# A change to a kernel

A Trainium2 kernel in Tile for eight cores. Each change is traced through the code before it is run; then its result is given, and at the end why.

## The inputs

From the reference program:

~~~python
D_MODEL = 2048
BATCH = 1
SEQ = 256
DEPTH = 2
N_META = 16
BLOCK = 128
META_PAD = BLOCK - N_META
SB_HEADS = 8
SB_HEAD_DIM = 128
SB_W = SB_HEADS * SB_HEAD_DIM
MLA_HEADS = 8
Q_LORA = 512
KV_LORA = 256
NOPE_DIM = 128
ROPE_DIM = 64
V_DIM = 128
MLA_W = MLA_HEADS * V_DIM
ROPE_THETA = 10000.0
D_FF = 5632
CONV_W = 3
EPS = 1e-6
IN_WIDTHS = (SB_W, SB_W, SB_W, Q_LORA, KV_LORA, ROPE_DIM, D_MODEL, D_MODEL)
D_IN = SB_W * 3 + Q_LORA + KV_LORA + ROPE_DIM + 2 * D_MODEL
kernel_name = "hybrid_stickbreak_mla_convglu"
_drawn_inputs = setup_float32
def setup_float32(seed: int = 0) -> dict:
    key = jax.random.key(0)
    ks = jax.random.split(key, 20)
    f32 = jnp.float32
    def nrm(k, shape, scale):
        return jax.random.normal(k, shape, f32) * scale
    def gain(k, shape):
        return 1.0 + 0.02 * jax.random.normal(k, shape, f32)
    return {
        "x": nrm(ks[0], (BATCH, SEQ, D_MODEL), 1.0),
        "meta_tokens": nrm(ks[1], (N_META, D_MODEL), 1.0),
        "norm_mix": gain(ks[2], (DEPTH, D_MODEL)),
        "w_in": nrm(ks[3], (DEPTH, D_MODEL, D_IN), D_MODEL ** -0.5),
        "q_norm": gain(ks[4], (DEPTH, Q_LORA)),
        "w_uq": nrm(ks[5], (DEPTH, Q_LORA, MLA_HEADS * (NOPE_DIM + ROPE_DIM)), Q_LORA ** -0.5),
        "kv_norm": gain(ks[6], (DEPTH, KV_LORA)),
        "w_ukv": nrm(ks[7], (DEPTH, KV_LORA, MLA_HEADS * (NOPE_DIM + V_DIM)), KV_LORA ** -0.5),
        "w_sb_out": nrm(ks[8], (DEPTH, SB_W, D_MODEL), SB_W ** -0.5),
        "w_mla_out": nrm(ks[9], (DEPTH, MLA_W, D_MODEL), MLA_W ** -0.5),
        "w_o": nrm(ks[10], (DEPTH, D_MODEL, D_MODEL), D_MODEL ** -0.5),
        "norm_ffn": gain(ks[11], (DEPTH, D_MODEL)),
        "w_up": nrm(ks[12], (DEPTH, D_MODEL, 2 * D_FF), D_MODEL ** -0.5),
        "conv_w": nrm(ks[13], (DEPTH, CONV_W, 2 * D_FF), CONV_W ** -0.5),
        "conv_b": nrm(ks[14], (DEPTH, 2 * D_FF), 0.02),
        "w_down": nrm(ks[15], (DEPTH, D_FF, D_MODEL), D_FF ** -0.5),
        "final_norm": gain(ks[16], (D_MODEL,)),
    }
def setup_float32(seed=0):
    import zlib
    import numpy as np
    out = dict(_drawn_inputs(seed))
    spreads = {}
    factors = {'norm_mix': 4.095,
     'q_norm': 8.0,
     'kv_norm': 8.0,
     'norm_ffn': 2.799,
     'conv_b': 2.814,
     'final_norm': 2.895}
    for name, (base, spread) in spreads.items():
        noise = np.random.default_rng([zlib.crc32(name.encode()), seed]).standard_normal(out[name].shape)
        drawn = base * np.exp(spread * noise) if base else spread * noise
        out[name] = __import__('jax').numpy.asarray(drawn.astype(out[name].dtype))
    for name, factor in factors.items():
        out[name] = (out[name] * factor).astype(out[name].dtype)
    return out
def setup_inputs():
    return {k: jnp.asarray(v).astype(jnp.bfloat16) for k, v in setup_float32(0).items()}
~~~

## The kernel

This version passes the check below. Parts that the changes do not touch are left out, as marked.

~~~python
import numpy as np
import ml_dtypes
import concourse.bass as bass
from concourse import mybir
BF = mybir.dt.bfloat16
HF = mybir.dt.float16
F32 = mybir.dt.float32
ACT = mybir.ActivationFunctionType
ALU = mybir.AluOpType
AX = mybir.AxisListType
A8 = ("core_a", "core_b", "hbm")
G8 = [list(range(8))]
EPS = 1e-6
T = 272
META = 16
TT = [(0, 16), (16, 144), (144, 272)]
CHUNKS = [(0, 144), (144, 272)]
FF = 704
NEG = -1e30
def input_shard_spec():
    return {
        "norm_ffn": (None, A8),
        "final_norm": (A8,),
        "w_uq": (None, None, A8),
        "w_ukv": (None, None, A8),
        "w_sb_out": (None, None, A8),
        "w_mla_out": (None, None, A8),
        "w_o": (None, None, A8),
        "w_down": (None, None, A8),
    }
# ... lines 31 to 52 left out
def kernel(tc, ins, outs):
    nc = tc.nc
    V, S, PE, GP, SP = nc.vector, nc.scalar, nc.tensor, nc.gpsimd, nc.sync
# ... lines 56 to 64 left out
    with ExitStack() as es:
        cp = es.enter_context(tc.sbuf_pool(name="cst", bufs=1))
        wp = es.enter_context(tc.sbuf_pool(name="wts", bufs=1))
        ap1 = es.enter_context(tc.sbuf_pool(name="act1", bufs=1))
        wk = es.enter_context(tc.sbuf_pool(name="work", bufs=2))
        pm = es.enter_context(tc.psum_pool(name="pm", bufs=5))
        pz = es.enter_context(tc.psum_pool(name="pz", bufs=3))
        def psum(name, dt=F32, pool=None):
            return (pool or pm).tile([128, 512] if dt == F32 else [128, 1024], dt, name=name, tag="z" if pool is pz else "b")
        SYNC = mybir.DependencyInfo(mybir.DependencyClass.Sync, mybir.DependencyReason.DATA)
        DEPTH = 3
        hist = []
        hold = []
        def ld(out_, in_):
            d = SP.dma_start(out=out_, in_=in_)
            if hold:
                tc.add_manual_dep(d.ins, hold.pop().ins.name, SYNC, reason="load behind an exchange")
            if len(hist) >= DEPTH:
                tc.add_manual_dep(d.ins, hist[-DEPTH].ins.name, SYNC, reason="load depth")
            hist.append(d)
            if small:
                small.pop(0)()
            return d
        small = []
        def tmpf(name, n):
            return wk.tile([128, n], F32, name=name, tag="tf", bufs=6)
        def tmpb(name, n, p=128):
            return wk.tile([p, n], HF, name=name, tag="tbf", bufs=12)
        W = [dict(), dict()]
        cb = cp.tile([128, 768], BF, name="cb")
        S.dma_start(out=cb[:, 0:128], in_=cb_d[:, 0:128])
        gm = cp.tile([16, 128], BF, name="gm")
        SP.dma_start(out=gm[:], in_=ins["norm_mix"][0].rearrange("(a p) -> a p", p=128))
        gl = cp.tile([32, 128], BF, name="gl")
        V.memset(gl[:], 1.0)
        xtok = []
        def load_x(i):
            ts, te = TT[i]
            t_ = wp.tile([128, 8, 256], BF, name=f"xtok{i}", tag=f"wd{i}")
            v_ = t_[0:te - ts].rearrange("p a b -> p (a b)")
            SP.dma_start(out=v_, in_=ins["meta_tokens"][:, :] if i == 0 else ins["x"][0, ts - META:te - META, :])
            xtok.append(v_)
        load_x(0)
        load_x(1)
        def load_gl():
            for l in range(2):
                SP.dma_start(out=gl[16 + 2 * l:18 + 2 * l, :], in_=ins["norm_mix"][l, bass.ds(pid * 256, 256)].rearrange("(a p) -> a p", p=128))
                S.dma_start(out=gl[20 + 2 * l:22 + 2 * l, :], in_=ins["norm_ffn"][l].rearrange("(a p) -> a p", p=128))
                SP.dma_start(out=gl[26 + l:27 + l, 0:64], in_=ins["q_norm"][l:l + 1, bass.ds(pid * 64, 64)])
                SP.dma_start(out=gl[26 + l:27 + l, 64:96], in_=ins["kv_norm"][l:l + 1, bass.ds(pid * 32, 32)])
        ident, perm, dup, ntri, negsb, negml = [cb[:, 128 * i:128 * i + 128] for i in range(6)]
        cf = cp.tile([128, 256], F32, name="cf")
        dupf, ntrif = cf[:, 0:128], cf[:, 128:256]
        idh = cp.tile([128, 128], HF, name="idh")
        V.tensor_copy(out=idh[:], in_=ident)
        identf = cp.tile([128, 128], F32, name="identf")
        V.tensor_copy(out=identf[:], in_=ident)
        grow = cp.tile([128, 256], BF, name="grow")
        frow = cp.tile([1, 256], BF, name="frow")
        S.dma_start(out=frow[:], in_=ins["final_norm"][:].rearrange("(a p) -> a p", a=1))
        tb = cp.tile([128, T], F32, name="tb")
        nonesf = cp.tile([128, 128], F32, name="nonesf")
        V.memset(nonesf[:], -1.0)
        sel2 = cp.tile([128, 2], BF, name="sel2")
# ... lines 129 to 131 left out
        nones = cp.tile([128, 128], BF, name="nones")
        V.memset(nones[:], -1.0)
        o2048 = cp.tile([128, 128], BF, name="o2048")
        V.memset(o2048[:], 1.0 / 2048)
        onesf = cp.tile([128, 128], F32, name="onesf")
        V.memset(onesf[:], 1.0)
        epst = cp.tile([128, 1], F32, name="epst")
        V.memset(epst[:], EPS)
        sel16 = cp.tile([16, 2, 128], F32, name="sel16")
        pgm = psum("pgm", BF)
        PE.transpose(pgm[:, 0:16], gm[:], ident[0:16, 0:16])
        gmix = cp.tile([128, 16], F32, name="gmix")
        V.tensor_copy(out=gmix[:], in_=pgm[:, 0:16])
        gall = cp.tile([128, 32], F32, name="gall")
        def trans_gl():
            pgl = psum("pgl", BF)
            PE.transpose(pgl[:, 0:32], gl[:], ident[0:32, 0:32])
            V.tensor_copy(out=gall[:], in_=pgl[:, 0:32])
            pgr = psum("pgr")
            PE.matmul(pgr[:, 0:256], lhsT=nones[0:1, :], rhs=frow[:], start=True, stop=True)
            S.activation(grow[:], pgr[:, 0:256], ACT.Copy, scale=-1.0)
        def load_c(l):
            src = ins["w_in"][l].rearrange("(k p) c -> p k c", p=128)
            wc = wp.tile([128, 16, 104], BF, name=f"wc{l}", tag="wc")
            ld(wc[:, :, 0:64], src[:, :, bass.ds(pid * 64 + 3072, 64)])
            ld(wc[:, :, 64:96], src[:, :, bass.ds(pid * 32 + 3584, 32)])
            ld(wc[:, :, 96:104], src[:, :, bass.ds(pid * 8 + 3840, 8)])
            W[l]["c"] = wc
        def load_qkv(l):
            src = ins["w_in"][l].rearrange("(k p) c -> p k c", p=128)
            for i, n in enumerate("qkv"):
                w = wp.tile([128, 16, 128], BF, name=f"w{n}{l}", tag=f"w{n}")
                for hf in range(2):
                    ld(w[:, 8 * hf:8 * hf + 8], src[:, 8 * hf:8 * hf + 8, bass.ds(pid * 128 + 1024 * i, 128)])
                W[l][n] = w
        def load_gate(l):
            src = ins["w_in"][l].rearrange("(k p) c -> p k c", p=128)
            for i in range(2):
                w = wp.tile([128, 16, 256], BF, name=f"wg{i}{l}", tag=f"wg{i}")
                for hf in range(4):
                    ld(w[:, 4 * hf:4 * hf + 4], src[:, 4 * hf:4 * hf + 4, bass.ds(pid * 256 + 3904 + 2048 * i, 256)])
                W[l][f"g{i}"] = w
        def load_lora(l):
            uq = wp.tile([128, 4, 256], BF, name=f"uq{l}", tag="uq")
            ukv = wp.tile([128, 2, 256], BF, name=f"ukv{l}", tag="ukv")
            wu = ins["w_uq"][l].rearrange("(q a) c -> q a c", a=4)
            ld(uq[:, :, 0:192], wu)
            SP.dma_start(out=uq[:, :, 192:224], in_=wu[:, :, 160:192])
            SP.dma_start(out=uq[:, :, 224:256], in_=wu[:, :, 128:160])
            ld(ukv[:], ins["w_ukv"][l].rearrange("(q a) c -> q a c", a=2))
            W[l]["uq"], W[l]["ukv"] = uq, ukv
        def load_br(l):
            for n, key in (("sb", "w_sb_out"), ("ml", "w_mla_out")):
                w = wp.tile([128, 8, 256], BF, name=f"w{n}{l}", tag=f"w{n}")
                src = ins[key][l].rearrange("(k p) c -> p k c", p=128)
                for hf in range(2):
                    ld(w[:, 4 * hf:4 * hf + 4], src[:, 4 * hf:4 * hf + 4])
                W[l][n] = w
        def load_wo(l):
            w = wp.tile([128, 16, 256], BF, name=f"wo{l}", tag="wo")
            src = ins["w_o"][l].rearrange("(k p) c -> p k c", p=128)
            for hf in range(4):
                ld(w[:, 4 * hf:4 * hf + 4], src[:, 4 * hf:4 * hf + 4])
            W[l]["o"] = w
        def up_off(jj):
            return 640 if jj == 10 else (jj % 2) * 768 + 128 * (jj // 2)
        def cwi(jj, t):
            i = 40 + t if jj == 10 else 20 * (jj % 2) + 5 * t + jj // 2
            return slice(i, i + 1)
        SEG = ((0, 704, 0), (704, 64, 5632 + 640), (768, 640, 5632))
        def load_cw(l):
            cw4 = wk.tile([44, 128], BF, name=f"cw4{l}", tag="cw4", bufs=2)
            def put(dst, src):
                small.append(lambda: SP.dma_start(out=dst, in_=src))
            for o, b in ((0, 0), (20, 5632)):
                put(cw4[o:o + 15, :], ins["conv_w"][l][:, bass.ds(pid * FF + b, 640)].rearrange("t (j f) -> t j f", f=128))
                put(cw4[o + 15:o + 20, :], ins["conv_b"][l, bass.ds(pid * FF + b, 640)].rearrange("(j f) -> j f", f=128))
            for o, b in ((0, 640), (64, 5632 + 640)):
                put(cw4[40:43, o:o + 64], ins["conv_w"][l][:, bass.ds(pid * FF + b, 64)])
                put(cw4[43:44, o:o + 64], ins["conv_b"][l:l + 1, bass.ds(pid * FF + b, 64)])
            W[l]["cw4"] = cw4
        def trans_cw(l):
            pc = psum(f"pcw{l}", BF)
            PE.transpose(pc[:, 0:44], W[l]["cw4"][:], ident[0:44, 0:44])
            cw = wk.tile([128, 44], F32, name=f"cw{l}", tag="cw", bufs=1)
            V.tensor_copy(out=cw[:, 0:20], in_=pc[:, 0:20])
            V.tensor_scalar(cw[:, 20:40], pc[:, 20:40], 0.5, None, ALU.mult)
            V.tensor_copy(out=cw[0:64, 40:44], in_=pc[0:64, 40:44])
            V.tensor_scalar(cw[64:128, 40:44], pc[64:128, 40:44], 0.5, None, ALU.mult)
            W[l]["cw"] = cw
        def load_up(l):
            ups = []
            src = ins["w_up"][l].rearrange("(k p) c -> p k c", p=128)
            for q in range(4):
                w = wp.tile([128, 4, 2 * FF], BF, name=f"wup{q}{l}", tag=f"wup{q}")
                for o, n_, b in SEG:
                    for i in range(1 if n_ == 64 else 2):
                        ks = slice(0, 4) if n_ == 64 else slice(2 * i, 2 * i + 2)
                        ld(w[:, ks, o:o + n_], src[:, 4 * q:4 * q + 4][:, ks, bass.ds(pid * FF + b, n_)])
                ups.append(w)
            W[l]["up"] = ups
        def load_down(l):
            dn = []
            src = ins["w_down"][l].rearrange("(r f) c -> f r c", r=8)
            for j in range(5):
                w = wp.tile([128, 8, 256], BF, name=f"wd{j}{l}", tag=f"wd{j}")
                for i in range(2):
                    ld(w[:, 4 * i:4 * i + 4], src[128 * j:128 * j + 128, 4 * i:4 * i + 4])
                dn.append(w)
            w = wp.tile([128, 4, 256], BF, name=f"wd5{l}", tag="wd5")
            ld(w[:], ins["w_down"][l].rearrange("(r f) c -> r f c", r=8)[:, 640:704].rearrange("r (p a) c -> r p a c", a=4))
            dn.append(w)
            W[l]["dn"] = dn
        h = ap1.tile([128, 2, T], F32, name="hres")
        xu = ap1.tile([128, 11, T + 2], HF, name="xu")
        V.memset(xu[:, :, 0:2], 0.0)
        NC = [ce - cs for cs, ce in CHUNKS]
        hgt = [ap1.tile([128, 16 * NC[c] + 16], HF, name=f"hg{c}", tag=f"hg{c}") for c in range(2)]
        sst = [ap1.tile([128, NC[c]], F32, name=f"ss{c}", tag=f"ss{c}") for c in range(2)]
        for s_ in sst:
            V.memset(s_[:], 0.0)
        def hgv(c, n):
            return hgt[c][:, 0:16 * n].rearrange("p (r a t) -> p r a t", r=8, a=2)
        ext = [ap1.tile([128, 32 * NC[c]], HF, name=f"ex{c}", tag=f"ex{c}") for c in range(2)]
        u4t = [ap1.tile([128, 12 * NC[c]], HF, name=f"u4{c}", tag=f"u4{c}") for c in range(2)]
        def exv(t, c, o, r, n):
            return t[c][:, o * n:(o + r) * n].rearrange("p (r t) -> p r t", r=r)
        def osb(c, n):
            return exv(ext, c, 0, 8, n)
        def oml(c, n):
            return exv(ext, c, 8, 8, n)
        def mrg(c, n):
            return ext[c][:, 16 * n:32 * n].rearrange("p (r a t) -> p r a t", r=8, a=2)
        def ub(c, j, n):
            return exv(ext, c, 8 * j, 8, n) if j < 4 else exv(u4t, c, 8 * (j - 4), 8 if j == 4 else 4, n)
        finbuf = [hgt[c][:, 0:8 * 258].rearrange("p (r f) -> p r f", r=8) for c in range(2)]
        cqb = [ap1.tile([128, 2, 4, NC[c]], HF, name=f"cq{c}") for c in range(2)]
        ckb = [ap1.tile([128, 2, 2, NC[c]], HF, name=f"ck{c}") for c in range(2)]
        krb = [ap1.tile([64, 2, NC[c]], HF, name=f"kr{c}") for c in range(2)]
        cst = [ap1.tile([16, NC[c]], F32, name=f"cst{c}") for c in range(2)]
        shared = [t[:] for t in hgt + sst + ext + u4t + cqb + ckb + krb + cst]
        def add_h(c, gi, cs, ce, a, ps, hg):
            n = ce - cs
            V.tensor_tensor(h[:, a, cs:ce], ps, h[:, a, cs:ce], ALU.add)
            V.tensor_scalar(hg[:, a, :], h[:, a, cs:ce], gall[:, 16 + 2 * gi + a:17 + 2 * gi + a], None, ALU.mult)
            bcast((hgv(c, n)[:, :, a, :], hg[:, a, :], "R p t -> S p R t"))
        def sq_h(cs, ce):
            n = ce - cs
            sq = wk.tile([128, 2, n], BF, name="sqs", tag="sqs", bufs=1)
            S.activation(sq[:], h[:, :, cs:ce], ACT.Square)
            return sq
        def send_ss(c, sq):
            n = sq.shape[2]
            ps = psum("pssq")
            for a in range(2):
                PE.matmul(ps[:, 0:n], lhsT=o2048[:], rhs=sq[:, a, :], start=a == 0, stop=a == 1)
            row = wk.tile([1, n], F32, name="ssrow", tag="ssrow", bufs=1)
            S.copy(row[:], ps[0:1, 0:n])
            bcast((sst[c][0:8, 0:n], row[:], "R p t -> S (R p) t"))
        def rstd_from(ps, n, tag):
            ln = tmpf("lnt", n)
            S.activation(ln[:], ps, ACT.Ln, bias=epst[:])
            rs = wk.tile([128, n], F32, name=f"rs{tag}", tag=f"rs{tag}", bufs=2)
            S.activation(rs[:], ln[:], ACT.Exp, scale=-0.5)
            return rs
        def get_rstd(c, n, tag):
            ps = psum("prs")
            PE.matmul(ps[:, 0:n], lhsT=onesf[:], rhs=sst[c][:, 0:n], start=True, stop=True)
            return rstd_from(ps[:, 0:n], n, tag)
        def logsig(x, n, np_):
            na = tmpb("lsa", n, 128)
            V.scalar_tensor_tensor(na[:np_], x, -1.0, x, ALU.mult, ALU.min)
            e = tmpf("lse", n)
            S.activation(e[:np_], na[:np_], ACT.Exp)
            ln = tmpf("lsl", n)
            S.activation(ln[:np_], e[:np_], ACT.Ln, bias=1.0)
            ls = tmpf("lss", n)
            V.scalar_tensor_tensor(ls[:np_], x, 0.0, ln[:np_], ALU.min, ALU.subtract)
            return ls
# ... lines 311 to 314 left out
        SP.dma_start(out=cb[:, 128:768], in_=cb_d[:, 128:768])
        SP.dma_start(out=tb[:], in_=tb_d[:, :])
        SP.dma_start(out=sel16[:].rearrange("p a b -> p (a b)"), in_=sel_d[:, :])
        lo = wp.tile([128, 4, 2 * FF], HF, name="hlo", tag="wup3")
        lov = [lo[:].rearrange("p a b -> p (a b)")[:, 16 * cs:16 * ce].rearrange("p (k t) -> p k t", k=16) for cs, ce in CHUNKS]
        xsl = wp.tile([128, 8, 256], BF, name="xsl", tag="wd4")
# ... lines 321 to 329 left out
        nsem = [0]
        def bcast(*sends):
            inc = 0
            for d in sends:
                inc += send(new_sem() if d is sends[0] else cc.sems[nsem[0] - 1], *d)
            arrived(cc.sems[nsem[0] - 1], inc, [d[0] for d in sends])
        def new_sem():
            nsem[0] += 1
            return cc.sems[nsem[0] - 1]
        def send(sem, dst, src, pat, sizes=None):
            return cc.remote_dma_broadcast_einops(dst, src, remote_sem=sem, repeat=pat, sizes=sizes)
        def arrived(sem, inc, dsts):
            cc.wait_inc(sem, inc, acquire=dsts)
        es.enter_context(tc.manual_schedule(engines={mybir.EngineType.PE}))
        rs0 = [wk.tile([128, CHUNKS[c][1] - CHUNKS[c][0]], F32, name=f"rs0{c}", tag="rsP", bufs=2) for c in range(2)]
        sqj = wp.tile([128, 8, 256], BF, name="sqj", tag="wd3")
        mss = {}
        def square(i):
            m = TT[i][1] - TT[i][0]
            mss[i] = wk.tile([128, 1], F32, name="ms0", tag="ms0", bufs=3)
            S.activation(sqj[0:m].rearrange("p a b -> p (a b)"), xtok[i], ACT.Square, scale=2048.0 ** -0.5, accum_out=mss[i][0:m])
        def xv(c):
            cs, ce = CHUNKS[c]
            return hgv(c, ce - cs).rearrange("p r a t -> p (r a) t")
        def x_meta():
            v = xv(0)
            pt = psum("pxm", BF, pool=pz)
            for k in range(16):
                PE.transpose(pt[:, 16 * k:16 * k + 16], xtok[0][:, 128 * k:128 * k + 128], ident[0:16, 0:16])
            ptv = pt[:, 0:256].rearrange("p (k t) -> p k t", k=16)
            xg = wk.tile([128, 16, 16], F32, name="xg", tag="lnc", bufs=1)
            V.tensor_tensor(xg[:], ptv, gmix[:].unsqueeze(2).to_broadcast([128, 16, 16]), ALU.mult)
            V.tensor_copy(out=v[:, :, 0:16], in_=xg[:])
            V.tensor_tensor(lov[0][:, :, 0:16], xg[:], v[:, :, 0:16], ALU.subtract)
        def x_rows(c, k):
            cs, ce = CHUNKS[c]
            o = TT[1 + c][0] - cs
            pt = psum(f"px{k}", BF, pool=pz)
            PE.transpose(pt[:, 0:128], xtok[1 + c][:, 128 * k:128 * k + 128], ident)
            S.activation(xv(c)[:, k, o:], pt[:, 0:128], ACT.Copy, scale=gmix[:, k:k + 1])
            V.scalar_tensor_tensor(lov[c][:, k, o:], pt[:, 0:128], gmix[:, k:k + 1], xv(c)[:, k, o:], ALU.mult, ALU.subtract)
        def latents(c, k, pcs):
            PE.matmul(pcs, lhsT=W[0]["c"][:, k, :], rhs=xv(c)[:, k, :], start=k == 0, stop=False)
            PE.matmul(pcs, lhsT=W[0]["c"][:, k, :], rhs=lov[c][:, k, :], start=False, stop=k == 15)
        def x_rstd(c):
            cs, ce = CHUNKS[c]
            n = ce - cs
            pms = psum("pms")
            for i in ((0, 1), (2,))[c]:
                ts, te = TT[i]
                m = te - ts
                dg = wk.tile([128, 128], F32, name="dg0", tag="P", bufs=2)
                V.tensor_scalar(dg[0:m, 0:m], ident[0:m, 0:m], mss[i][0:m], None, ALU.mult)
                PE.matmul(pms[:, ts - cs:te - cs], lhsT=onesf[0:m, :], rhs=dg[0:m, 0:m], start=True, stop=True)
            lnt = tmpf("ln0", n)
            S.activation(lnt[:], pms[:, 0:n], ACT.Ln, bias=epst[:])
            S.activation(rs0[c][:], lnt[:], ACT.Exp, scale=-0.5)
        for l in range(2):
# ... lines 388 to 390 left out
            QC = [(qs, 144), (144, 272)]
            UC = [(us, 144), (144, 272)]
            XF = F32 if l == 0 else HF
            nts, nos = (ntrif, nonesf) if l == 0 else (ntri, nones)
            qT = ap1.tile([128, T], HF, name="qT", tag="qT")
            kT = ap1.tile([128, T], HF, name="kT", tag="kT")
            vT = ap1.tile([128, T], HF, name="vT", tag="vT")
            vtok = ap1.tile([128, 3, 128], HF, name="vtok", tag="vtok")
            gts = ap1.tile([128, 4, T], HF, name="gts", tag="gts")
            qn = ap1.tile([128, T], XF, name="qn", tag="qn")
            qr = ap1.tile([128, T], XF, name="qr", tag="qr")
            kn = ap1.tile([128, T], XF, name="kn", tag="kn")
            kr = ap1.tile([128, T], XF, name="kr", tag="kr")
            vm = ap1.tile([128, T], HF, name="vm", tag="vm")
            vmtok = ap1.tile([128, 3, 128], HF, name="vmtok", tag="vmtok")
# ... lines 406 to 410 left out
            KH = [2 * r + a for a in range(2) for r in range(8)]
            def proj(c, lhs, name, s0):
                cs, ce = CHUNKS[c]
                v = hgv(c, ce - cs)
                ps = psum(name)
                for k in KH:
                    PE.matmul(ps[:, 0:ce - s0], lhsT=lhs(k), rhs=v[:, k // 2, k % 2, s0 - cs:], start=k == 0, stop=k == 15)
                return ps[:, 0:ce - s0], rsP[c][:, s0 - cs:]
            def p_c(c):
                cs, ce = CHUNKS[c]
                n = ce - cs
                v = hgv(c, n)
                ps = psum("pc")[:104, 0:n]
                for k in KH:
                    PE.matmul(ps, lhsT=w["c"][:, k, :], rhs=v[:, k // 2, k % 2, :], start=k == 0, stop=k == 15)
                rsP[c] = get_rstd(c, n, "P")
                return p_cfin(c, ps)
            def p_cfin(c, ps):
                cs, ce = CHUNKS[c]
                n = ce - cs
                rs = rsP[c]
                cn = tmpf("cn", n)
                V.tensor_tensor(cn[:104], ps, rs[:104], ALU.mult)
                csd = wk.tile([104, 2, n], HF, name="csd", tag="csd", bufs=1)
                gc = gall[0:104, 26 + l:27 + l]
                V.tensor_scalar(csd[:, 0, :], cn[:104], gc, None, ALU.mult)
                if l == 0:
                    V.scalar_tensor_tensor(csd[:, 1, :], cn[:104], gc, csd[:, 0, :], ALU.mult, ALU.subtract)
                bcast(*[x for v in range(nv) for x in (
                    (cqb[c][:, v], csd[0:64, v, :], "R (p a) t -> S (R p) a t", dict(p=16)),
                    (ckb[c][:, v], csd[64:96, v, :], "R (p a) t -> S (R p) a t", dict(p=16)),
                    (krb[c][:, v], csd[96:104, v, :], "R p t -> S (R p) t"))])
                csq = wk.tile([104, n], BF, name="csq", tag="csq", bufs=1)
                S.activation(csq[:], cn[:104], ACT.Square)
                return csq
            def p_csend(c, csq):
                cs, ce = CHUNKS[c]
                n = ce - cs
                psq = psum("pcsq")
                PE.matmul(psq[0:2, 0:n], lhsT=sel2[0:104, :], rhs=csq[:], start=True, stop=True)
                crow = wk.tile([2, n], F32, name="crow", tag="crow", bufs=1)
                S.copy(crow[:], psq[0:2, 0:n])
                bcast((cst[c][:], crow[:], "R p t -> S (R p) t"))
            def p_q(c):
                s0, ce = QC[c]
                ps, rs = proj(c, lambda k: w["q"][:, k, :], "pq", s0)
                V.scalar_tensor_tensor(qT[:, s0:ce], ps, 128.0 ** -0.5, rs, ALU.mult, ALU.mult)
            def p_kv(c, n_, dst):
                cs, ce = CHUNKS[c]
                ps, rs = proj(c, lambda k: w[n_][:, k, :], "p" + n_, cs)
                V.tensor_tensor(dst[:, cs:ce], ps, rs, ALU.mult)
            def gate(c, m):
                s0, ce = QC[c]
                n = ce - s0
                ps, rs = proj(c, lambda k: w[f"g{m // 2}"][:, k, 128 * (m % 2):128 * (m % 2) + 128], "pg", s0)
                gx = tmpb("gx", n, 128)
                V.tensor_tensor(gx[:], ps, rs, ALU.mult)
                ls = logsig(gx[:], n, 128)
                S.activation(gts[:, m, s0:ce], ls[:], ACT.Exp)
            def vtrans(c, src, dst):
                cs, ce = CHUNKS[c]
                for t, (ts, te) in enumerate(TT):
                    if ts >= cs and te <= ce:
                        pt = psum("pvt", HF)
                        PE.transpose(pt[0:te - ts, 0:128], src[:, ts:te], idh[:])
                        S.copy(dst[0:te - ts, t, :], pt[0:te - ts, 0:128])
            def sb_attn(c):
                cs, ce = QC[c]
                n = ce - cs
                nk = 2 if c == 0 else 3
                zs, sps, q0s = [], [], []
                for t in range(nk):
                    ks, ke = TT[t]
                    kl = ke - ks
                    q0 = max(cs, ks) - cs
                    z = psum(f"pz{t}", pool=pz)
                    diag = ke > cs
                    PE.matmul(z[:kl, q0:n], lhsT=kT[:, ks:ke], rhs=qT[:, cs + q0:ce], start=True, stop=not diag)
                    if diag:
                        o = max(cs - ks, 0)
                        PE.matmul(z[:kl, q0:ke - cs], lhsT=ident[:kl, :kl], rhs=negsb[:kl, o:kl], start=False, stop=True)
                    zz = z[:kl, q0:n]
                    az = tmpf("az", n)
                    S.activation(az[:kl, q0:n], zz, ACT.Abs)
                    ez = tmpf("ez", n)
                    S.activation(ez[:kl, q0:n], az[:kl, q0:n], ACT.Exp, scale=-1.0)
                    lz = tmpf("lz", n)
                    S.activation(lz[:kl, q0:n], ez[:kl, q0:n], ACT.Ln, bias=1.0)
                    sp = wk.tile([128, n], XF, name="spz", tag=f"spz{t}", bufs=1)
                    V.scalar_tensor_tensor(sp[:kl, q0:n], zz, 0.0, lz[:kl, q0:n], ALU.max, ALU.add)
                    zs.append(z)
                    sps.append(sp)
                    q0s.append(q0)
                yield
                vtrans(c, vT, vtok)
                wts = []
                for t in range(nk):
                    kl = TT[t][1] - TT[t][0]
                    z = zs[t]
                    for t2 in range(t, nk):
                        kl2 = TT[t2][1] - TT[t2][0]
                        lhs = (nts if t2 == t else nos)[:kl2, :kl]
                        PE.matmul(z[:kl, q0s[t2]:n], lhsT=lhs, rhs=sps[t2][:kl2, q0s[t2]:n], start=False, stop=t2 == nk - 1,
                                  skip_group_check=True)
                    wt = wk.tile([128, n], HF, name="wtz", tag=f"wtz{t}", bufs=1)
                    S.activation(wt[:kl, q0s[t]:n], z[:kl, q0s[t]:n], ACT.Exp)
                    wts.append(wt)
                yield
                po = psum("po")
                for t in range(nk):
                    kl = TT[t][1] - TT[t][0]
                    PE.matmul(po[:, q0s[t]:n], lhsT=vtok[:kl, t, :], rhs=wts[t][:kl, q0s[t]:n], start=t == 0, stop=t == nk - 1)
                os_ = tmpb("os_", n, 128)
                S.copy(os_[:], po[:, 0:n])
                bcast((osb(c, n), os_[:], "R p t -> S p R t"))
            def mla_attn(c):
# ... lines 527 to 531 left out
                lnc = wk.tile([128, 2 * n], F32, name="lnc", tag="lnc", bufs=1)
                S.activation(lnc[:], p1[:, 0:2 * n], ACT.Ln, bias=epst[:])
                rqk = wk.tile([128, 2 * n], F32, name="rqk", tag="rqk", bufs=1)
# ... lines 535 to 544 left out
                def lora(name, wt, o, src, m):
                    ps = psum(name)
                    for a in range(m * nv):
                        PE.matmul(ps[:, 0:n], lhsT=wt[:, a % m, o:o + 128], rhs=src[c][:, a // m, a % m, :], start=a == 0, stop=a == m * nv - 1)
                    return ps[:, 0:n]
# ... lines 550 to 560 left out
                PT = wk.tile([128, 3, n], HF, name="PT", tag="PT", bufs=1)
                qtl = []
                for t, (ts, te) in enumerate(TT):
# ... lines 564 to 571 left out
                    nm = wk.tile([128, 1], F32, name="nm", tag="nm")
                    V.tensor_reduce(nm[:ql], ps[:ql, 0:te], AX.X, ALU.max, negate=True)
                    P = wk.tile([128, T], HF, name="P", tag="P")
                    sm = wk.tile([128, 1], F32, name="sm", tag="sm")
                    S.activation(P[:ql, 0:te], ps[:ql, 0:te], ACT.Exp, bias=nm[:ql], accum_out=sm[:ql])
                    ri = wk.tile([128, 1], F32, name="ri", tag="ri")
                    V.reciprocal(ri[:ql], sm[:ql])
                    P2 = wk.tile([128, T], HF, name="P2", tag="P2")
# ... lines 580 to 598 left out
            def branch(c, mid=None):
                cs, ce = QC[c]
                n = ce - cs
                ms = wk.tile([128, 2, n], HF, name="ms", tag="ms")
                for a in range(2):
                    ts_ = []
                    for i, (wn, ob) in enumerate((("sb", osb), ("ml", oml))):
                        ps = psum("pbr")
                        for k in range(8):
                            PE.matmul(ps[:, 0:n], lhsT=w[wn][:, k, 128 * a:128 * a + 128], rhs=ob(c, n)[:, k, :], start=k == 0, stop=k == 7)
                        t_ = tmpf("mt", n)
                        V.tensor_tensor(t_[:], ps[:, 0:n], gts[:, 2 * i + a, cs:ce], ALU.mult)
                        ts_.append(t_)
                    V.tensor_tensor(ms[:, a, :], ts_[0][:], ts_[1][:], ALU.add)
                    bcast((mrg(c, n)[:, :, a, :], ms[:, a, :], "R p t -> S p R t"))
                    if a == 0 and mid is not None:
                        mid()
            def out_proj(c):
                cs, ce = QC[c]
                n = ce - cs
                hg = wk.tile([128, 2, n], HF, name="hgs", tag="hgs")
                pss = [psum(f"pwo{a}") for a in range(2)]
                for half in range(2):
                    for a in range(2):
                        for k in KH[8 * half:8 * half + 8]:
                            PE.matmul(pss[a][:, 0:n], lhsT=w["o"][:, k, 128 * a:128 * a + 128], rhs=mrg(c, n)[:, k // 2, k % 2, :], start=k == 0, stop=k == 15)
                        if half:
                            add_h(c, 2 + l, cs, ce, a, pss[a][:, 0:n], hg)
                return sq_h(cs, ce)
            rsF = [None, None]
            yt, th, usem, late, prev, todo = {}, {}, {}, [], [], []
            def up_tile(c, jj):
                cs, ce = QC[c]
                n = ce - cs
                cw = w["cw"]
                ps = psum("pup")
                for k in KH:
                    PE.matmul(ps[:, 0:n], lhsT=w["up"][k // 4][:, k % 4, up_off(jj):up_off(jj) + 128], rhs=hgv(c, n)[:, k // 2, k % 2, :],
                              start=k == 0, stop=k == 15)
                if rsF[c] is None:
                    rsF[c] = get_rstd(c, n, "F")
                V.tensor_tensor(xu[:, jj, 2 + cs:2 + ce], ps[:, 0:n], rsF[c][:], ALU.mult)
                cs, ce = UC[c]
                n = ce - cs
                y0 = tmpf("y0", n)
                S.activation(y0[:], xu[:, jj, 2 + cs:2 + ce], ACT.Identity, bias=cw[:, cwi(jj, 3)], scale=cw[:, cwi(jj, 2)])
                prev.append((c, jj, y0))
                if jj % 2 == 0:
                    for f in todo:
                        f()
                    todo.clear()
                if len(prev) >= (3 if jj % 2 == 0 else 4):
                    conv_pair()
            def conv_pair():
                pair = [prev.pop(0) for _ in range(1 if prev[0][1] == 10 else 2)]
                y1s = []
                for c, jj, y0 in pair:
                    cs, ce = UC[c]
                    y1 = tmpf("y1", ce - cs)
                    V.scalar_tensor_tensor(y1[:], xu[:, jj, 1 + cs:1 + ce], w["cw"][:, cwi(jj, 1)], y0[:], ALU.mult, ALU.add)
                    y1s.append(y1)
                for (c, jj, y0), y1 in zip(pair, y1s):
                    cs, ce = UC[c]
                    y = tmpb("y", ce - cs, 128)
                    V.scalar_tensor_tensor(y[:], xu[:, jj, cs:ce], w["cw"][:, cwi(jj, 0)], y1[:], ALU.mult, ALU.add)
                    yt[c, jj] = y
                c, jj = pair[0][:2]
                if rsF[1] is None:
                    late.append(lambda: (act_a(c, jj), glu_a(c, jj // 2), glu_b(c, jj // 2)))
                else:
                    act_a(c, jj)
                    glu_a(c, jj // 2)
                    todo.append(lambda: glu_b(c, jj // 2))
            def act_a(c, jj):
                n = UC[c][1] - UC[c][0]
                t_ = tmpb("th", n, 128)
                S.activation(t_[:], yt[c, jj][:], ACT.Tanh, scale=0.5)
                th[c, jj] = t_
            def glu_a(c, j):
                n = UC[c][1] - UC[c][0]
                m = 128 if j < 5 else 64
                a = yt[c, 2 * j]
                if j < 5:
                    g = yt[c, 2 * j + 1][:]
                else:
                    g = tmpb("ygc", n, 64)[:]
                    S.copy(g, a[64:128, :])
                yy = tmpb("yy", n, 128)
                V.tensor_tensor(yy[:m], a[:m], g, ALU.mult)
                yt[c, 2 * j] = yy
            def glu_b(c, j):
                n = UC[c][1] - UC[c][0]
                m = 128 if j < 5 else 64
                u = tmpb("u", n, 128)
                V.scalar_tensor_tensor(u[:m], th[c, 2 * j][:m], 1.0, yt[c, 2 * j][:m], ALU.add, ALU.mult)
                if j in (0, 4):
                    usem[c] = [new_sem(), 0, []]
                dst = ub(c, j, n)
                usem[c][1] += send(usem[c][0], dst, u[:m], "R p t -> S p R t" if j < 5 else "R (p a) t -> S (R p) a t", None if j < 5 else dict(p=16))
                usem[c][2].append(dst)
                if j in (3, 5):
                    arrived(*usem[c])
            def drain():
                while prev:
                    conv_pair()
                for f in todo:
                    f()
                todo.clear()
            def rstd_late():
                rsF[1] = get_rstd(1, QC[1][1] - QC[1][0], "F")
                for f in late:
                    f()
                late.clear()
            def down(c, mid=None):
                cs, ce = UC[c]
                n = ce - cs
                pss = [psum(f"pd{a}") for a in range(2)]
                hg = wk.tile([128, 2, n], HF, name="hgs", tag="hgs")
                for a in range(2):
                    for j in range(6):
                        nk = 8 if j < 5 else 4
                        for k in range(nk):
                            PE.matmul(pss[a][:, 0:n], lhsT=w["dn"][j][:, k, 128 * a:128 * a + 128], rhs=ub(c, j, n)[:, k, :],
                                      start=j == 0 and k == 0, stop=j == 5 and k == nk - 1)
                        if a == 0 and j == 2 and mid is not None:
                            mid()
                    add_h(c, 1, cs, ce, a, pss[a][:, 0:n], hg)
                return sq_h(cs, ce)
            def down_final(c):
                cs, ce = UC[c]
                n = ce - cs
                ps = psum("pdf")
                for a in range(2):
                    PE.matmul(ps[:, 128 * a:128 * a + 128], lhsT=h[:, a, cs:ce], rhs=identf[:], start=a == 0, stop=False, skip_group_check=True)
                for j in range(6):
                    nk = 8 if j < 5 else 4
                    for k in range(nk):
                        PE.matmul(ps[:, 0:256], lhsT=ub(c, j, n)[:, k, :], rhs=w["dn"][j][:, k, :], start=False, stop=j == 5 and k == nk - 1,
                                  skip_group_check=True)
                fin = wk.tile([128, 258], HF, name="fins", tag="fins", bufs=1)
                sq = wk.tile([128, 256], BF, name="sqf", tag="sqs", bufs=1)
                ms = wk.tile([128, 1], F32, name="msf", tag="msf")
                S.activation(sq[:], ps[:, 0:256], ACT.Square, scale=2048.0 ** -0.5, accum_out=ms[:])
                V.tensor_tensor(fin[:, 0:256], ps[:, 0:256], grow[:], ALU.mult)
                V.tensor_copy(out=fin[:, 256:257].bitcast(BF), in_=ms[:])
                V.tensor_tensor(fin[:, 257:258].bitcast(BF), ms[:], fin[:, 256:257].bitcast(BF), ALU.subtract)
                bcast((finbuf[c], fin[:], "R p f -> S p R f"))
            if l == 0:
                with tc.manual_schedule(engines={mybir.EngineType.DVE, mybir.EngineType.Activation}):
                    square(0)
                    x_meta()
                    pcs = [psum(f"pc{c}")[:104, 0:CHUNKS[c][1] - CHUNKS[c][0]] for c in range(2)]
                    for k in range(16):
                        x_rows(0, k)
                        if k >= 8:
                            latents(0, k - 8, pcs[0])
                    square(1)
                    for k in range(16):
                        x_rows(1, k)
                        if k < 8:
                            latents(0, k + 8, pcs[0])
                        if k == 9:
                            trans_gl()
                            x_rstd(0)
                            cq0 = p_cfin(0, pcs[0])
                    square(2)
                    for k in range(8):
                        latents(1, k, pcs[1])
                    p_csend(0, cq0)
                    for k in range(8, 16):
                        latents(1, k, pcs[1])
                    p_q(0)
                    x_rstd(1)
                    cq1 = p_cfin(1, pcs[1])
            else:
                cq0 = p_c(0)
                send_ss(1, p_sqB)
                p_q(0)
                p_csend(0, cq0)
            p_kv(0, "k", kT)
            sbA, sbB, mlA, mlB = sb_attn(0), sb_attn(1), mla_attn(0), mla_attn(1)
            if l == 1:
                cq1 = p_c(1)
            p_kv(0, "v", vT)
            p_csend(1, cq1)
            next(sbA)
            if l == 0:
                for a in range(2):
                    pt = psum(f"ph{a}", BF)
                    for i, (ts, te) in enumerate(TT):
                        PE.transpose(pt[:, ts:te], xsl[0:te - ts, i, 128 * a:128 * a + 128], ident[0:te - ts, 0:te - ts])
                    V.tensor_copy(out=h[:, a, :], in_=pt[:, 0:T])
                V.tensor_copy(out=cf[:], in_=cb[:, 256:512])
                load_up(0)
                load_down(0)
            p_q(1)
            p_kv(1, "k", kT)
            next(sbA)
            p_kv(1, "v", vT)
            next(mlA)
            next(sbA, None)
# ... lines 800 to 819 left out
            with tc.manual_schedule(engines={mybir.EngineType.DVE, mybir.EngineType.Activation}):
# ... lines 821 to 825 left out
                if l == 0:
                    hold.append(cc.last_trigger)
                    load_c(1)
                    load_qkv(1)
                    load_lora(1)
                up_tile(0, 2)
                send_ss(1, sqB)
                for jj in range(3, 6):
                    up_tile(0, jj)
                rstd_late()
                for jj in range(6, 11):
                    up_tile(0, jj)
                for jj in range(11):
                    up_tile(1, jj)
                drain()
                if l == 0:
                    hold.append(cc.last_trigger)
                    load_gate(1)
                    load_br(1)
# ... lines 845 to 849 left out
                    load_down(1)
                else:
                    S.preload_act_table_set("natural_log_exp_and_others")
                    down_final(0)
                    down_final(1)
        for c in range(2):
            fb = finbuf[c]
            ssv = hgt[c][:, 0:8 * 258].bitcast(BF).rearrange("p (r f) -> p r f", r=8)[:, :, 256:258]
            ms_ = wk.tile([128, 1], F32, name="fms", tag="fms")
            V.tensor_reduce(ms_[:], ssv, AX.XY, ALU.add)
            ln = wk.tile([128, 1], F32, name="fln", tag="fln")
            S.activation(ln[:], ms_[:], ACT.Ln, bias=epst[:])
            rs = wk.tile([128, 1], F32, name="frs", tag="frs")
            S.activation(rs[:], ln[:], ACT.Exp, scale=-0.5)
            ot = ext[c][:, 0:2048].bitcast(BF).rearrange("p (r f) -> p r f", r=8)
            dst = out[0, 128 * c:128 * c + 128, :].rearrange("p (r f) -> p r f", r=8)
            V.tensor_scalar(ot[:, 0:4], fb[:, 0:4, 0:256], rs[:], None, ALU.mult)
            SP.dma_start(out=dst[:, 0:4], in_=ot[:, 0:4])
            S.activation(ot[:, 4:8], fb[:, 4:8, 0:256], ACT.Copy, scale=rs[:])
            S.dma_start(out=dst[:, 4:8], in_=ot[:, 4:8])
~~~

## The check

Each version is built for the chip and then run in the instruction-level simulator with its race detector on. The run must end, and the outputs must be finite and agree with the reference within bounds. A version can fail by a data race, a semaphore race, a deadlock, NaN or inf, wrong values, a read of memory that it has not written, or a refusal by the build. The simulator fills memory that was never written with NaN and refuses most reads of bytes that still belong to an earlier tile. Tile gives a tile its slot at its first write; tiles of one tag take their slots in the order in which the code first writes them, while other ready work may be reordered; a deadlock over slots is found when the kernel is built.

## Change 1, to the kernel above

~~~diff
--- before.py
+++ after.py
@@ -246,7 +246,7 @@
         xu = ap1.tile([128, 11, T + 2], HF, name="xu")
         V.memset(xu[:, :, 0:2], 0.0)
         NC = [ce - cs for cs, ce in CHUNKS]
-        hgt = [ap1.tile([128, 16 * NC[c] + 16], HF, name=f"hg{c}", tag=f"hg{c}") for c in range(2)]
+        hgt = [ap1.tile([128, 16 * NC[c] + 32], HF, name=f"hg{c}", tag=f"hg{c}") for c in range(2)]
         sst = [ap1.tile([128, NC[c]], F32, name=f"ss{c}", tag=f"ss{c}") for c in range(2)]
         for s_ in sst:
             V.memset(s_[:], 0.0)
@@ -264,7 +264,7 @@
             return ext[c][:, 16 * n:32 * n].rearrange("p (r a t) -> p r a t", r=8, a=2)
         def ub(c, j, n):
             return exv(ext, c, 8 * j, 8, n) if j < 4 else exv(u4t, c, 8 * (j - 4), 8 if j == 4 else 4, n)
-        finbuf = [hgt[c][:, 0:8 * 258].rearrange("p (r f) -> p r f", r=8) for c in range(2)]
+        finbuf = [hgt[c][:, 0:16 * 130].rearrange("p (r a f) -> p r a f", r=8, a=2) for c in range(2)]
         cqb = [ap1.tile([128, 2, 4, NC[c]], HF, name=f"cq{c}") for c in range(2)]
         ckb = [ap1.tile([128, 2, 2, NC[c]], HF, name=f"ck{c}") for c in range(2)]
         krb = [ap1.tile([64, 2, NC[c]], HF, name=f"kr{c}") for c in range(2)]
@@ -626,7 +626,7 @@
                             add_h(c, 2 + l, cs, ce, a, pss[a][:, 0:n], hg)
                 return sq_h(cs, ce)
             rsF = [None, None]
-            yt, th, usem, late, prev, todo = {}, {}, {}, [], [], []
+            yt, th, usem, late, prev, todo, wait = {}, {}, {}, [], [], [], []
             def up_tile(c, jj):
                 cs, ce = QC[c]
                 n = ce - cs
@@ -635,8 +635,17 @@
                 for k in KH:
                     PE.matmul(ps[:, 0:n], lhsT=w["up"][k // 4][:, k % 4, up_off(jj):up_off(jj) + 128], rhs=hgv(c, n)[:, k // 2, k % 2, :],
                               start=k == 0, stop=k == 15)
+                wait.append((c, jj, ps))
                 if rsF[c] is None:
+                    if jj == 0:
+                        return
                     rsF[c] = get_rstd(c, n, "F")
+                while wait:
+                    up_out(*wait.pop(0))
+            def up_out(c, jj, ps):
+                cs, ce = QC[c]
+                n = ce - cs
+                cw = w["cw"]
                 V.tensor_tensor(xu[:, jj, 2 + cs:2 + ce], ps[:, 0:n], rsF[c][:], ALU.mult)
                 cs, ce = UC[c]
                 n = ce - cs
@@ -726,23 +735,24 @@
                 return sq_h(cs, ce)
             def down_final(c):
                 cs, ce = UC[c]
-                n = ce - cs
-                ps = psum("pdf")
+                fin = wk.tile([128, 2, 130], HF, name="fins", tag="fins", bufs=1)
+                pss = [psum(f"pdf{a}") for a in range(2)]
                 for a in range(2):
-                    PE.matmul(ps[:, 128 * a:128 * a + 128], lhsT=h[:, a, cs:ce], rhs=identf[:], start=a == 0, stop=False, skip_group_check=True)
-                for j in range(6):
-                    nk = 8 if j < 5 else 4
-                    for k in range(nk):
-                        PE.matmul(ps[:, 0:256], lhsT=ub(c, j, n)[:, k, :], rhs=w["dn"][j][:, k, :], start=False, stop=j == 5 and k == nk - 1,
-                                  skip_group_check=True)
-                fin = wk.tile([128, 258], HF, name="fins", tag="fins", bufs=1)
-                sq = wk.tile([128, 256], BF, name="sqf", tag="sqs", bufs=1)
-                ms = wk.tile([128, 1], F32, name="msf", tag="msf")
-                S.activation(sq[:], ps[:, 0:256], ACT.Square, scale=2048.0 ** -0.5, accum_out=ms[:])
-                V.tensor_tensor(fin[:, 0:256], ps[:, 0:256], grow[:], ALU.mult)
-                V.tensor_copy(out=fin[:, 256:257].bitcast(BF), in_=ms[:])
-                V.tensor_tensor(fin[:, 257:258].bitcast(BF), ms[:], fin[:, 256:257].bitcast(BF), ALU.subtract)
-                bcast((finbuf[c], fin[:], "R p f -> S p R f"))
+                    PE.matmul(pss[a][:, 0:128], lhsT=h[:, a, cs:ce], rhs=identf[:], start=True, stop=False)
+                for a in range(2):
+                    ps = pss[a][:, 0:128]
+                    for j in range(6):
+                        nk = 8 if j < 5 else 4
+                        for k in range(nk):
+                            PE.matmul(ps, lhsT=ub(c, j, 128)[:, k, :], rhs=w["dn"][j][:, k, 128 * a:128 * a + 128], start=False,
+                                      stop=j == 5 and k == nk - 1)
+                    sq = wk.tile([128, 128], BF, name="sqf", tag="sqs")
+                    ms = wk.tile([128, 1], F32, name="msf", tag="msf")
+                    S.activation(sq[:], ps, ACT.Square, scale=2048.0 ** -0.5, accum_out=ms[:])
+                    V.tensor_tensor(fin[:, a, 0:128], ps, grow[:, 128 * a:128 * a + 128], ALU.mult)
+                    V.tensor_copy(out=fin[:, a, 128:129].bitcast(BF), in_=ms[:])
+                    V.tensor_tensor(fin[:, a, 129:130].bitcast(BF), ms[:], fin[:, a, 128:129].bitcast(BF), ALU.subtract)
+                    bcast((finbuf[c][:, :, a, :], fin[:, a, :], "R p f -> S p R f"))
             if l == 0:
                 with tc.manual_schedule(engines={mybir.EngineType.DVE, mybir.EngineType.Activation}):
                     square(0)
@@ -750,24 +760,27 @@
                     pcs = [psum(f"pc{c}")[:104, 0:CHUNKS[c][1] - CHUNKS[c][0]] for c in range(2)]
                     for k in range(16):
                         x_rows(0, k)
-                        if k >= 8:
-                            latents(0, k - 8, pcs[0])
                     square(1)
+                    for k in range(10):
+                        latents(0, k, pcs[0])
                     for k in range(16):
                         x_rows(1, k)
-                        if k < 8:
-                            latents(0, k + 8, pcs[0])
-                        if k == 9:
+                        if k < 6:
+                            latents(0, k + 10, pcs[0])
+                        if k == 6:
                             trans_gl()
+                        if k == 8:
                             x_rstd(0)
+                        if k == 13:
                             cq0 = p_cfin(0, pcs[0])
                     square(2)
+                    p_q(0)
                     for k in range(8):
                         latents(1, k, pcs[1])
                     p_csend(0, cq0)
                     for k in range(8, 16):
                         latents(1, k, pcs[1])
-                    p_q(0)
+                    p_kv(0, "k", kT)
                     x_rstd(1)
                     cq1 = p_cfin(1, pcs[1])
             else:
@@ -775,7 +788,7 @@
                 send_ss(1, p_sqB)
                 p_q(0)
                 p_csend(0, cq0)
-            p_kv(0, "k", kT)
+                p_kv(0, "k", kT)
             sbA, sbB, mlA, mlB = sb_attn(0), sb_attn(1), mla_attn(0), mla_attn(1)
             if l == 1:
                 cq1 = p_c(1)
@@ -830,10 +843,10 @@
                     load_lora(1)
                 up_tile(0, 2)
                 send_ss(1, sqB)
-                for jj in range(3, 6):
+                for jj in range(3, 7):
                     up_tile(0, jj)
                 rstd_late()
-                for jj in range(6, 11):
+                for jj in range(7, 11):
                     up_tile(0, jj)
                 for jj in range(11):
                     up_tile(1, jj)
@@ -853,17 +866,16 @@
                     down_final(0)
                     down_final(1)
         for c in range(2):
-            fb = finbuf[c]
-            ssv = hgt[c][:, 0:8 * 258].bitcast(BF).rearrange("p (r f) -> p r f", r=8)[:, :, 256:258]
             ms_ = wk.tile([128, 1], F32, name="fms", tag="fms")
+            ssv = hgt[c][:, 0:16 * 130].bitcast(BF).rearrange("p (q f) -> p q f", q=16)[:, :, 128:130]
             V.tensor_reduce(ms_[:], ssv, AX.XY, ALU.add)
             ln = wk.tile([128, 1], F32, name="fln", tag="fln")
             S.activation(ln[:], ms_[:], ACT.Ln, bias=epst[:])
             rs = wk.tile([128, 1], F32, name="frs", tag="frs")
             S.activation(rs[:], ln[:], ACT.Exp, scale=-0.5)
-            ot = ext[c][:, 0:2048].bitcast(BF).rearrange("p (r f) -> p r f", r=8)
-            dst = out[0, 128 * c:128 * c + 128, :].rearrange("p (r f) -> p r f", r=8)
-            V.tensor_scalar(ot[:, 0:4], fb[:, 0:4, 0:256], rs[:], None, ALU.mult)
-            SP.dma_start(out=dst[:, 0:4], in_=ot[:, 0:4])
-            S.activation(ot[:, 4:8], fb[:, 4:8, 0:256], ACT.Copy, scale=rs[:])
-            S.dma_start(out=dst[:, 4:8], in_=ot[:, 4:8])
+            fb = hgt[c][:, 0:16 * 130].rearrange("p (q f) -> p q f", q=16)[:, :, 0:128]
+            ot = ext[c][:, 0:2048].bitcast(BF).rearrange("p (q f) -> p q f", q=16)
+            dst = out[0, 128 * c:128 * c + 128, :].rearrange("p (q f) -> p q f", q=16)
+            for i, q in enumerate((SP, S)):
+                V.tensor_scalar(ot[:, 8 * i:8 * i + 8], fb[:, 8 * i:8 * i + 8], rs[:], None, ALU.mult)
+                q.dma_start(out=dst[:, 8 * i:8 * i + 8], in_=ot[:, 8 * i:8 * i + 8])
~~~

### Trace

1. The hunks in order.
- `hgt`: +32 fp16 elements instead of +16, per chunk.
- `finbuf`: view of `hgt[c]` changes from 8×258 to 8×2×130.
- `wait` list, `up_tile` and `up_out`: tile 0's evacuation is deferred; touches PSUM tag `b`, `xu`, `rsF`, tag `tf`.
- `down_final`: two PSUM tiles, `fins` [128,2,130], `sqf` in tag `sqs` without `bufs`, two broadcasts per chunk (two semaphores).
- Layer-0 prologue: `latents`, `trans_gl`, `x_rstd`, `p_cfin`, `p_q` and `p_kv(0,"k")` reordered; `p_kv` indented into the `else`.
- `rstd_late` comes after tile 6 instead of 5.
- Tail: 16×130 views; both halves scaled on VectorE.

2. Bounds. `NC` is 144 and 128. `hgt[1]` holds 16·128+32 = 2080 elements, and `0:16 * 130` is 2080: an exact fit. `hgt[0]` holds 2336. The old 8·258 = 2064 equalled the old 2048+16. The view `hgv(1,128)` stops at 2048, so it stays inside.

3. Tail layout. The broadcast stores sender r, half a at block 2r+a of 130 elements. `rearrange("p (q f) -> p q f", q=16)` gives q = 2r+a. Columns 128:130 hold the two BF pieces of that half's mean square, so `ssv` sums 32 numbers, every one written by a broadcast. The output column is 256r+128a+f = 128q+f, matching `dst`. `ot` uses 2048 elements of `ext[c]`, which holds at least 4096. `rs` is F32 [128,1], a legal per-partition scalar. The tail needs both halves: each `bcast` calls `arrived` with its own destination, and `fb` and `ssv` come after both. Values and ordering close here.

4. Does a peer write `finbuf` while this core still reads `hgt`? A peer's first broadcast follows its whole a=0 loop, `for j in range(6)`, which needs u for all j from every core. This core's u for j=5 depends on `up_tile(c,10)`. The Trainium skill states that matmuls start and complete in program order, so this core's earlier reads of `hgv(c)` are done by then. Sending half 0 early keeps that chain. For `ot` over `ext[c]`, the peers' u landed before `down_final(c)`, and the local PE reads of both halves precede `rs`, which needs both halves' sums.

5. `down_final` arithmetic. For each a: `start=True` on the h·identity matmul, then 5·8+4 = 44 matmuls with `start=False`, the last one stopping. Both identity matmuls come first, but `pss[0]` and `pss[1]` are separate tiles and therefore separate banks, so the skill's warning about two groups clearing each other's bits in one bank does not apply. `ub(c, j, 128)` replaces n: the old output covered all 128 rows of `ps`, `finbuf` needs 128 tokens, and chunk 1 is 272−144 = 128. For chunk 0, `us` is set in a left-out line, but the old `grow` multiply read 128 rows written with n columns, and the output chunk is 128 rows, so n was 128. `w["dn"][j][:, k, 128*a:...]` lies within 256 columns. Each VectorE instruction takes one PSUM input at most (`ps`; `grow` is in SBUF). The writes to `fin` go to SBUF, where 2-byte writes are legal.

6. Slots there. Tag `b` takes 4 tiles across both calls, with 5 slots. `fins` has one slot: chunk 1's first write waits for chunk 0's two sends, which wait on nothing later. `msf` has the default two slots; the third `ms` waits for VectorE reads already issued. The sent half `fin[:,0,:]` and the half being written, `fin[:,1,:]`, are disjoint bytes.

7. `sqf` now has tag `sqs` with the pool default of 2, while `sq_h` gives `bufs=1`. Would that break a dependency? The output is scratch that nobody reads, so one or two slots give the same values. How the builder settles two counts for one tag cannot be read from the printed lines. Space growth is 32 bytes per `hgt` and up to 576 for a second `sqs` slot. The total cannot be formed because some tiles of `mla_attn` are left out; this stays a small risk.

8. Semaphores. Each bcast takes a fresh `cc.sems` entry, so two more are used, about 54 instead of 52 by count. No wait shares one, so no increment can meet another wait. The length of `cc.sems` is left out.

9. `up_tile`. For (0,0): `wait` = [tile 0], `rsF[0]` is None and jj is 0, so it returns holding one bank. For (0,1): two entries, `get_rstd` runs, then `up_out` runs for 0 and 1 in order. From (0,2) on, one entry enters and leaves each time. For c=1, `rstd_late` has set `rsF[1]`, so (1,0) does not return early. The lines issuing tiles 0 and 1 are left out, but both must precede the printed `up_tile(0, 2)`. Even with `out_proj(1)` between them, live `b` tiles are at most 1+2+1+1 = 5, and VectorE frees `pwo` without tile 0. Last trip: `wait` is empty after (1,10), so `drain` misses nothing.

10. `prev` now: after (0,2) it has 3 entries, so pair (0,1) is convolved; after (0,4) pair (2,3); after (0,6) pair (4,5). With `rsF[1]` still None, that third pair now goes to `late`. `rstd_late` runs glu for j = 0, 1, 2 in order; `usem` is made at j=0, pair (6,7) comes through `todo` as j=3, and `arrived` follows. Tag `tbf`: six y, then th, yy, u twice make 12; the 13th tile reuses y(0,0), whose readers `act_a` and `glu_a` are already issued. Tag `tf` at tile 6: three y0 plus two y1 make 5 of 6, and then `lnt`. No cycle.

11. `sst` reuse. Layer 1 rewrites `sst[0]` and `sst[1]` only after `down` of that chunk, which needs every core's u for it. That u depends on `rsF[c]`, hence on this core's read. The later reads remain ordered.

12. Prologue. All 16 `x_rows(0,k)`, then `latents(0, 0..9)`, then k=0..5 issue `latents(0, 10..15)`: 16 in all, start at 0, stop at 15. `trans_gl` at 6 writes `gall` before `p_cfin` at 13 reads it; `x_rstd(0)` at 8 uses `mss[0]` and `mss[1]`, both squared earlier. `rs0[0]` exists before `p_cfin` and `p_q`, if the left-out line binds `rsP` to it in layer 0, as the old `p_cfin` required. Tag `b`: pc0, pgl, pgr, pms are 4 live; `pq` is the fifth; pc1 takes pgl's slot, emptied at k=6.

13. `p_q(0)` reads all of `xv(0)`, complete after `x_rows(0,15)` and `x_meta`. `p_kv(0,"k")` needs `W[0]["k"]`, which `load_qkv` sets in the same call as q. Could PE waiting for wq or wk block its own load? Those tags are fresh in layer 0; the loads that wait on PE, `load_up(0)` over `hlo` in `wup3` among them, are issued later. `p_csend(0)` still precedes `p_cfin(1)`, so the single `csq` slot is safe. In layer 1 `p_kv(0,"k")` runs once, in the `else`.

14. Weighing. No printed line gives a fault. The riskiest access is the early half-0 broadcast into peers' `hgt`, closed by the `for j in range(6)` loop before it. Residual doubts are the two slot counts for `sqs`, the small space growth and the length of `cc.sems`, none of them decided by printed lines. The forecast is a pass.

Verdict before the run: it passes the check (chance of passing: 83 in 100).

### Result

The version was refused by the build.

~~~text
AssertionError: In a pool, same tags must have the same bufs, align_bytes and offset, but bufs 2 != 1 or align_bytes 32 != 32 or offset None != None for sqs
~~~

## Trying a fix

Step 7 found this fault. The message's bufs 2 is the pool default that `sqf` now takes from `wk`; its 1 is the `bufs=1` of `sqs` in `sq_h`. Both share tag `sqs`. The repair must give the tag one count; restoring `bufs=1` on `sqf` adds no space.

~~~diff
--- before.py
+++ after.py
@@ -747,5 +747,5 @@
                             PE.matmul(ps, lhsT=ub(c, j, 128)[:, k, :], rhs=w["dn"][j][:, k, 128 * a:128 * a + 128], start=False,
                                       stop=j == 5 and k == nk - 1)
-                    sq = wk.tile([128, 128], BF, name="sqf", tag="sqs")
+                    sq = wk.tile([128, 128], BF, name="sqf", tag="sqs", bufs=1)
                     ms = wk.tile([128, 1], F32, name="msf", tag="msf")
                     S.activation(sq[:], ps, ACT.Square, scale=2048.0 ** -0.5, accum_out=ms[:])
~~~

Both allocations of tag `sqs` now name one slot, so the builder's comparison holds. Each `sqf` waits only for the previous Square on the same engine, whose scratch nobody reads, so no cycle over slots arises, and the second slot's space is not needed. What remains is whatever the refusal hid: the space total with the larger `hgt`, the length of `cc.sems`, and the order of the early half broadcasts and the deferred tile. None shows a fault in the printed lines. Chance of passing: 82 in 100.

The patched version passed the check.

The run confirms the count on `sqs` and shows that the refusal hid no second fault; the version was not run on a chip. The patch cures the fault for the check and keeps the whole change but the second slot, which `sqf` alone asked for. The forecast's "waits only for the previous Square", "whose scratch nobody reads", is false of a tile from `sq_h`: `send_ss` reads it in its matmuls, so the first `sqf` also waits for those. No other printed tag clashes. The larger `hgt` and the two sends passed with everything else, not tested alone.

## Why change 1 failed

All tiles of one tag in one pool must declare the same `bufs`, and a line that gives none declares the pool's default: `wk` is opened with `tc.sbuf_pool(name="work", bufs=2)`. The rule comes from the builder's own assertion. Before the change the line in `down_final` was protected by its explicit count, `tag="sqs", bufs=1`, which the rewrite for two halves dropped.

On a chip. The build refuses this version, so no program exists and nothing reaches a chip.

The trace in hindsight. Step 7 saw the fault but did not judge it. It quoted both counts, asked whether they would "break a dependency", answered that one or two slots give the same values, and left the clash as something that "cannot be read from the printed lines". Step 14 carried it as a residual doubt and still forecast a pass. The assumption left unchecked was that a tag can carry two counts.

Printed code pointed the other way: the removed line carried `bufs=1`, and other `wk` tags with several makers agree in their effective count. `lnc` has `bufs=1` on both lines, `rsP` has 2 on both, and `P` has `bufs=2` on one line and the default 2 on the other. A tag names one set of slots, so two sizes for that set have no single meaning.

Step 7's "up to 576" bytes is the size of `sq_h`'s [128, 2, 144] BF tile, correct as arithmetic, but the patched version has no second slot. Step 6 says `msf` has "the default two slots", so the default was known and had only to be compared. Step 5's bank reasoning and step 2's exact fit of 2080 recount correctly.

To carry over. When a change rewrites a tile line that shares a tag with other lines of the same pool, compare the effective `bufs`, the pool's default included, across all of them; the builder refuses a tag whose counts differ. Its assertion asks the same of `align_bytes` and `offset`, which agreed here.
